# A change to a kernel

A Trainium2 kernel in raw Bass. Each change is traced through the code before it is run; then its result is given, and at the end why.

## The inputs

From the reference program:

~~~python
D_MODEL = 1024
BATCH = 1
SEQ = 256
DEPTH = 1
HEAD_DIM = 64
BRANCH_WIDTH = D_MODEL // 2
N_BRANCHES = 4
N_HEADS = BRANCH_WIDTH // HEAD_DIM
SSM_HEADS = N_HEADS
SSM_GROUPS = 2
SSM_STATE = 128
SSM_CONV = 4
SSM_CHUNK = 256
SSM_BC = SSM_GROUPS * SSM_STATE
SSM_CONV_DIM = BRANCH_WIDTH + 2 * SSM_BC
MOBA_BLOCK = 256
MOBA_TOPK = 3
MOBA_Q_CHUNK = 64
FOX_Q_BLOCK = 128
SWA_WINDOW = 128
SWA_KV_HEADS = 2
REL_BUCKETS = 32
REL_MAX_EXACT = REL_BUCKETS // 2
REL_MAX_DISTANCE = 1024
N_BIAS_HEADS = 2 * N_HEADS
D_FF = 256 * math.ceil(8 * D_MODEL / 3 / 256)
NORM_EPS = 1e-6
SPLIT_SIZES = (
    BRANCH_WIDTH,
    SSM_CONV_DIM,
    SSM_HEADS,
    3 * BRANCH_WIDTH,
    3 * BRANCH_WIDTH,
    N_HEADS,
    BRANCH_WIDTH,
    2 * SWA_KV_HEADS * HEAD_DIM,
    N_BRANCHES * D_MODEL,
)
D_IN_PROJ = sum(SPLIT_SIZES)
SPLIT_POINTS = [int(v) for v in np.cumsum(SPLIT_SIZES)[:-1]]
CHUNK = 64
Q_BLOCK = 128
N_MIX_HEADS = D_MODEL // HEAD_DIM
RWKV_DECAY_LORA = 64
def setup_inputs(seed=0):
    out = dict(first_inputs(seed))
    for name, value in second_inputs(seed + 1).items():
        if name != "x":
            out[name + "_2"] = value
    return out
def setup_inputs(seed=0):
    import zlib
    import numpy as np
    out = dict(_drawn_inputs(seed))
    spreads = {}
    factors = {'conv_b': 3.3,
     'sinks': 2.795,
     'rwkv_w2_2': 6.622,
     'rwkv_a0_2': 4.159,
     'rwkv_k_k_2': 118.866,
     'rwkv_k_a_2': 3.15,
     'rwkv_gn_g_2': 15.496,
     'rwkv_gn_b_2': 39.949,
     'mla_q_norm_g_2': 8.0,
     'mla_kv_norm_g_2': 8.0,
     'mla_q_qk_g_2': 8.0,
     'mla_k_qk_g_2': 8.0,
     'gdn_o_norm_g_2': 13.124,
     'ln_ffn_g_2': 3.564,
     'rwkv_r_k_2': 4.069}
    for name, (base, spread) in spreads.items():
        noise = np.random.default_rng([zlib.crc32(name.encode()), seed]).standard_normal(out[name].shape)
        drawn = base * np.exp(spread * noise) if base else spread * noise
        out[name] = jnp.asarray(drawn.astype(out[name].dtype))
    for name, factor in factors.items():
        out[name] = (out[name] * factor).astype(out[name].dtype)
    return out
~~~

## The kernel

This version passes the check below. Parts that the changes do not touch are left out, as marked.

~~~python
from contextlib import ExitStack
import concourse.bass as bass
from concourse import mybir
F32 = mybir.dt.float32
F32R = mybir.dt.float32r
I32 = mybir.dt.int32
ALU = mybir.AluOpType
ACT = mybir.ActivationFunctionType
AX_X = mybir.AxisListType.X
P = 128
S = 256
TT = S // P
D = 1024
KD = D // P
HD = 64
NH = 8
BW = 512
# ... lines 18 to 24 left out
MH, QK, NOPE, ROPE = 4, 96, 64, 32
# ... lines 26 to 41 left out
JOBS = [("in1", i, j) for i in range(11) for j in range(2)]
# ... lines 43 to 49 left out
JOB_AT = {j: k for k, j in enumerate(JOBS)}
SPLIT_IN2 = 3
SPLIT = ("in1", "branch", "out1", "ffn1", "down1", "out2", "ffn2", "down2")
PIECE = 2048
PIECES = [(n, i, j) for n, i, w in CHUNKS if n in SPLIT or (n == "in2" and i < SPLIT_IN2)
          for j in range(-(-w // PIECE))]
_first = PIECES.index(("out2", 0, 0))
PIECES[_first:_first + 4] = [("out2", i, j) for j in range(2) for i in range(2)]
# ... lines 58 to 64 stand in the diff
           ("q_norm", 2), ("kv_norm", 1), ("g_conv", 36), ("g_alog", 1), ("g_dtb", 1), ("o_norm", 1),
           ("q_qk", 96), ("k_qk", 96), ("w2a2", 384), ("g2", 384), ("uq", 768), ("ukv", 512),
           ("inv_freq", 16), ("strict", 128), ("incl", 128), ("levels", LEVELS * 128), ("blockones", 128), ("pair_rows", 384)]
CONSTS = [("ident", 128), ("causal", 256), ("ssd_mask", 384), ("mla_mask", 256), ("ones", 256)]
# ... lines 69 to 74 left out
    return out, at
PCOL, NP1 = columns(PARAMS)
# ... lines 77 to 83 stand in the diff
def weight_slots(kind, index):
    k = CHUNK_AT[kind, index]
# ... lines 86 to 91 left out
def ring(names, banks, start=0):
    return [(name, banks[(start + k) % len(banks)]) for k, name in enumerate(names)]
HIGH = [4, 5, 6, 7]
# ... lines 95 to 101 stand in the diff
FILLS += ring([("mla_ss",), ("lora", 0), ("lora", 1), ("lora", 2), ("lora", 3), ("rw_g", 0), ("rw_g", 1),
               ("mla_q", 0), ("mla_q", 1), ("mla_kv", 0), ("mla_kv", 1), ("kk_ss",)]
# ... lines 104 to 137 left out
def build(nc, x, weights, params, params2, consts, tables, rel_bias, norm_final, positions, table_dram, out):
    with ExitStack() as ctx:
        def sb(name, shape, dt=F32):
            return ctx.enter_context(nc.sbuf_tensor(name, shape, dt))
        sems = {}
        def sem(name):
            if name not in sems:
                sems[name] = ctx.enter_context(nc.semaphore(name))
            return sems[name]
# ... lines 147 to 150 left out
        def over(name, place, at, shape):
            return nc.alloc_sbuf_tensor_at(name, [P] + shape, F32R, offset=places[place] + 4 * at)
# ... lines 153 to 155 left out
        HN = placed("HN", [P, TT, D])
        HT = placed("HT", [P, KD, S])
        PRM = sb("PRM", [P, NP1])
        CST = sb("CST", [P, NC])
        NF = sb("NF", [P, D])
# ... lines 161 to 163 left out
        STAT = sb("STAT", [P, 64])
        SM8 = placed("SM8", [P, 1792])
        DECAY_PARTS = over("DECAY_PARTS", "SM8", 1280, [512])
# ... lines 167 to 170 left out
        ARENA = placed("ARENA", [P, 26112])
# ... lines 172 to 176 left out
        W_LOW = [[over(f"W_LOW{b}{i}", "ARENA", at, [PIECE]) for i, at in enumerate(ats)]
                 for b, ats in enumerate(((12288, 24064), (4096, 6144), (6912, 8960)))]
        HID1_HIGH, HID1_LOW = over("HID1_HIGH", "ARENA", 0, [FF1_KT, S]), over("HID1_LOW", "ARENA", 16384, [FF1_KT, S])
        HID2_HIGH, HID2_LOW = over("HID2_HIGH", "ARENA", 8192, [FF2_KT, S]), over("HID2_LOW", "ARENA", 16384, [FF2_KT, S])
        OUT2_PARTS = [(over(f"OUT2_HIGH{i}", "ARENA", a, [PIECE]), over(f"OUT2_LOW{i}", "ARENA", b, [PIECE]))
# ... lines 182 to 187 stand in the diff
            n = 1
            for v in shape:
                n *= v
            a = ARENA[:, at:at + n]
            if len(shape) == 2:
                a = a.rearrange("p (a b) -> p a b", a=shape[0])
            return a
        def prm(name, j=0, n=1):
            a = PCOL[name][0] + j
            return PRM[:, a:a + n]
# ... lines 198 to 204 left out
        def cst(name):
            a, b = CCOL[name]
            return CST[:, a:b]
# ... lines 208 to 211 left out
        ident = cst("ident")
# ... lines 213 to 216 left out
        XBC = area(8192, 8, S)
        CQ1, CK1 = area(10240, 4, S), area(11264, 4, S)
# ... lines 219 to 225 stand in the diff
        CB = area(20992, 2, 384)
        XDT = area(21760, TT, BW)
        SB_, PB_, PT_ = area(22784, 2, 384), area(23552, 2, 384), area(24320, 2, 384)
        YT_HIGH = [over(f"YT_HIGH{i}", "ARENA", at, [4, S]) for i, at in enumerate((8192, 9216))]
        YT_LOW = [over(f"YT_LOW{i}", "ARENA", at, [4, S]) for i, at in enumerate((16384, 22016))]
# ... lines 231 to 266 left out
        VM = area(19008, TT, MH * HD)
        SQQ = area(19520, 8, QK)
        QTm, KTm = area(20288, MH, S), area(21312, MH, S)
        COS, SIN, ROT = area(22336, TT, 16), area(22368, TT, 16), area(19520, 4, 128)
        YM = NF[:, 0:512].rearrange("p (t w) -> p t w", t=TT)
        YT2 = HT
        HF2 = area(24576, 2, 512)
        BK = [ctx.enter_context(nc.psum_tensor(f"bank{i}", [P, 512], F32)) for i in range(8)]
# ... lines 275 to 278 left out
        def fill_arrived(eng, name):
            eng.wait_ge(sem("fills_written"), FILL_AT[name] + 1)
            return bank_of(name)
        def fill_out(ins, name):
            ins.then_inc(sem(f"fill_out{FILLS[FILL_AT[name]][1]}"), 1)
        def wait_fill_out(eng, name):
            f = FILL_AT[name]
            eng.wait_ge(sem(f"fill_out{FILLS[f][1]}"), FILL_USES[f] + 1)
        def job_arrived(eng, job):
            eng.wait_ge(sem("jobs_written"), JOB_AT[job] + 1)
            return job_bank(job)
        def job_out(ins, job):
            ins.then_inc(sem(f"job_out{JOB_AT[job] % 4}"), 1)
        def wait_job_out(eng, job):
            j = JOB_AT[job]
            eng.wait_ge(sem(f"job_out{j % 4}"), j // 4 + 1)
# ... lines 295 to 315 left out
        def wait_piece_used(eng, k):
            kind, i, j = PIECES[k]
            if (kind, i) in TOKEN_CHUNKS and j == 0:
                eng.wait_ge(sem("first_halves"), TOKEN_CHUNKS.index((kind, i)) + 1)
            elif kind in ("ffn1", "ffn2", "in1", "in2"):
                eng.wait_ge(sem("jobs_written"), JOB_AT[kind, i, j] + 1)
            elif kind == "branch":
                eng.wait_ge(sem("jobs_written"), JOB_AT[kind, i, 2 * j + 1] + 1)
            elif kind in ("out1", "out2"):
                eng.wait_ge(sem("jobs_written"), JOB_AT[kind, i, 1] + 1)
# ... lines 326 to 335 left out
        def wait_gate_piece_used(eng, p):
            i, j = GATE_PIECES[p]
            if j == 3:
                eng.wait_ge(sem("jobs_written"), JOB_AT["gate", i, 1] + 1)
            else:
# ... lines 341 to 346 stand in the diff
        @block.sync
        def _(sp):
            for k, (kind, i, width) in enumerate(CHUNKS):
                if k >= NRING:
                    was, n = CHUNKS[k - NRING][0:2]
                    if (was, n, 0) in PIECE_AT:
                        sp.wait_ge(sem("pieces_split"), max(PIECE_AT[p] for p in PIECES if p[:2] == (was, n)) + 1)
                    else:
                        sp.wait_ge(sem("jobs_written"), max(JOB_AT[j] for j in JOBS if j[:2] == (was, n)) + 1)
# ... lines 356 to 382 left out
        NEGM, RSUM, RREC, ESINK = [STAT[:, 8 + 4 * i:12 + 4 * i].rearrange("p (u t) -> p u t", u=2) for i in range(4)]
# ... lines 384 to 394 left out
        def _(pe):
# ... lines 396 to 402 left out
            def open_fill(name):
                f = state["fill"]
                assert FILLS[f][0] == name, (FILLS[f], name)
                b = FILLS[f][1]
                if FILL_USES[f]:
                    pe.wait_ge(sem(f"fill_out{b}"), FILL_USES[f])
                return BK[b]
# ... lines 410 to 544 left out
            def row_of(h, n, sign):
                a = ident if sign > 0 else negident[:, :]
# ... lines 547 to 608 stand in the diff
                w = gate_parts(p)[0:2]
                for tt in range(TT):
                    if j == 0:
                        o = open_job(("gate", i, tt))
                        state["job"] += (1 if tt == 0 else -1)
                    else:
                        o = job_bank(("gate", i, tt))
                    ins = product3(o[:, :], [[part[:, k, tt * P:(tt + 1) * P] for k in (2 * j, 2 * j + 1)] for part in first],
                                   [[part[:, k, :] for k in range(2)] for part in w], first=(j == 0), last=(j == 3))
                    if j == 3:
                        close_job(ins)
                if j < 3:
                    ins.then_inc(sem("gate_pieces_read"), 1)
            for i in range(3, 10):
                wait_job_out(pe, ("in1", i, 0))
                wait_job_out(pe, ("in1", i, 1))
# ... lines 625 to 654 stand in the diff
                        o = open_job(("branch", i, 2 * dc + tt))
# ... lines 656 to 665 stand in the diff
                for b in range(4):
                    f = FILL_AT[fills, b]
                    pe.wait_ge(sem(f"fill_out{FILLS[f][1]}"), FILL_USES[f])
# ... lines 669 to 802 left out
            filler(0)
            for b in range(4):
# ... lines 805 to 811 stand in the diff
                if u > NU:
                    values(u - 1)
# ... lines 814 to 817 left out
                    if last:
                        close_fill(ins)
# ... lines 820 to 826 stand in the diff
            o = open_fill(("g_ss",))
            row_sums(o[:, 0:P], GSQ[0])
            close_fill(row_sums(o[:, P:2 * P], GSQ[1]))
# ... lines 830 to 849 left out
            for spots in head_pairs("by_b"):
                for o, n, m, c, h in spots:
                    pb, t = place(h)
                    pe.matmul(o[:, n * S:n * S + P], A3[pb:pb + HD, t, c * P:(c + 1) * P],
                              R3[pb:pb + HD, t, c * P:(c + 1) * P], start=True, stop=True)
                for q in range(2):
                    for o, n, m, c, h in spots:
                        pb, t = place(h)
# ... lines 858 to 871 left out
            for spots in head_pairs("by_k"):
                for o, n, m, c, h in spots:
                    pb, t = place(h)
# ... lines 875 to 901 left out
            def outputs(names, parts, state_q, state):
                for o, t, last in tile_slots(names):
                    for c in range(2):
                        for n, (a, b) in enumerate(parts):
                            for h in (2 * t, 2 * t + 1):
                                pb = HD * (h % 2)
# ... lines 908 to 915 left out
            def carried(name, keys):
                banks = open_halves((name, 0), (name, 1))
                for h in range(RH):
                    pb, t = place(h)
# ... lines 920 to 923 left out
            def inner_products(gs):
                banks = open_halves(("gqk", gs[0]), ("gqk", gs[1]))
                for n in range(2):
                    for o, g in zip(banks, gs):
                        m, c, h = PLACES[2 * g + n]
                        pb, t = place(h)
# ... lines 930 to 943 left out
            def rwkv_between(lv):
# ... lines 945 to 959 left out
                else:
# ... lines 961 to 967 left out
                    for spots in head_pairs("gkk"):
                        for q in range(2):
                            for o, n, m, c, h in spots:
                                pb, t = place(h)
# ... lines 972 to 977 left out
            def delta_between(lv):
                if lv == 1:
                    wait_fill_out(pe, ("sa", 0))
                    o = open_fill(("st",))
                    for h in range(RH):
                        pb, t = place(h)
# ... lines 984 to 1099 left out
            for h in range(RH):
                pb, t = place(h)
# ... lines 1102 to 1151 left out
        def _(act):
# ... lines 1153 to 1192 left out
            def scale_second(m):
                act.wait_ge(sem("token_scales"), 2 * TOKEN_NORMS[m] + 2)
                src, scale = (HN, TWO_SCALES[:, 1, 1:2]) if m == 2 else (X, RSTD[:, 1:2])
                act.activation(HN[:, 1, 512:D], src[:, 1, 512:D], ACT.Copy, scale=scale).then_inc(sem("hn1_second"), 1)
            def split_high(k):
                if k >= len(PIECES):
                    return
                kind, i, _ = PIECES[k]
                slot, turn = weight_slots(kind, i)
                act.wait_ge(sem(f"weights_in{slot}"), 16 * turn)
                if PIECES[k] == ("in2", 0, 0):
                    act.wait_ge(sem("hidden_split"), FF1_CHUNKS)
                elif PIECES[k] == ("in2", 0, 1):
                    fill_arrived(act, ("down1", 3))
                elif PIECES[k][0:2] in (("down1", 5), ("down2", 7)):
                    wait_piece_used(act, k - (3 if PIECES[k] in OWN_PARTS else 2))
                elif k >= 2 and kind != "out2":
                    wait_piece_used(act, k - 2)
                act.activation(piece_parts(k)[0], piece_source(k), ACT.Copy).then_inc(sem("pieces_high"), 1)
# ... lines 1212 to 1229 left out
            def gate_high(p):
                if p >= len(GATE_PIECES):
                    return
                slot, turn = weight_slots("gate", GATE_PIECES[p][0])
                act.wait_ge(sem(f"weights_in{slot}"), 16 * turn)
                if p >= 2:
                    wait_gate_piece_used(act, p - 2)
                high, _, src = gate_parts(p)
                act.activation(high, src, ACT.Copy).then_inc(sem("gate_high"), 1)
            def conv_tap(n, release=True):
# ... lines 1240 to 1252 left out
                if half and release:
                    act.wait_ge(sem("conv_tap"), n + 1)
                    act.sem_inc(sem(f"job_out{JOB_AT[job] % 4}"), 1)
# ... lines 1256 to 1270 left out
            def flat(t):
                return t.rearrange("p a b -> p (a b)")
# ... lines 1273 to 1293 left out
            act.activation(EALOG[0:NH, :], prm("a_log")[0:NH, :], ACT.Exp).then_inc(sem("a_ready"), 1)
# ... lines 1295 to 1310 left out
            def exps(u):
                br, h = ALL_UNITS[u]
# ... lines 1313 to 1322 stand in the diff
                    return
                if br == 3:
                    act.activation(ESINK[:, u % 2, :], NEGM[:, u % 2, :], ACT.Exp, bias=prm("sinks", h))
                for tt, (c0, c1) in enumerate(((0, P), (P, 384))):
                    ins = act.activation(p[:, c0:c1], s[:, c0:c1], ACT.Exp, bias=NEGM[:, u % 2, tt:tt + 1],
                                         scale=-1.0, accum_out=RSUM[:, u % 2, tt:tt + 1])
                ins.then_inc(sem("probs_ready"), 1)
            def take_probs_T(u):
                if ALL_UNITS[u][0] == 0:
# ... lines 1332 to 1382 stand in the diff
                    .then_inc(sem("operand_high"), 1)
            out1 = PIECE_AT["out1", 0, 0]
# ... lines 1385 to 1446 left out
            act.activation(levels[HD:P, 0:5, 0:HD], levels[HD:P, 0:5, HD:P], ACT.Copy).then_inc(sem("selectors_by_act"), 1)
# ... lines 1448 to 1639 left out
        def _(dve):
            steps = [0]
            def link(ins):
                steps[0] += 1
                ins.then_inc(sem("dve_steps"), 1)
                dve.wait_ge(sem("dve_steps"), steps[0])
            def bc(ap, shape):
                return ap.to_broadcast(shape)
            def flat(t):
                return t.rearrange("p a b -> p (a b)")
            def token_scale(m, tt):
# ... lines 1651 to 1672 left out
                dve.tensor_scalar(HN[:, tt, 0:n], src[:, tt, 0:n], scale, None, ALU.mult).then_inc(sem(f"hn{tt}_ready"), 1)
# ... lines 1674 to 1770 left out
            dve.tensor_scalar(DECAY, SPX[:, 0:S], EALOG[0:NH, :], -1.0, ALU.mult, ALU.mult).then_inc(sem("dt_ready"), 1)
# ... lines 1772 to 1799 left out
            def gate_low(p):
                if p >= len(GATE_PIECES):
                    return
                dve.wait_ge(sem("gate_high"), p + 1)
                high, low, src = gate_parts(p)
                dve.tensor_tensor(low, src, high.bitcast(F32), ALU.subtract).then_inc(sem("gate_split"), 1)
# ... lines 1806 to 1811 left out
            def bias_scores(u):
                br, h = ALL_UNITS[u]
                dve.wait_ge(sem("scores_written"), u + 1)
                if u >= 2:
                    dve.wait_ge(sem("probs_ready"), u - 1)
                o, s = BK[4 + u % 2], SB_[:, u % 2, :]
# ... lines 1818 to 1882 stand in the diff
                    job = ("branch", i, j)
                    if tt and (i, dc) != (3, 1):
                        split_low(PIECE_AT["branch", i, dc] + 2)
# ... lines 1886 to 1889 left out
                    if n >= 2:
                        dve.wait_ge(sem("mixed_by_pool"), n - 1)
# ... lines 1892 to 1898 stand in the diff
                operand_high_arrived()
                fill_out(dve.tensor_tensor(flat(OVER_HN[:, 2 * b:2 * b + 2, :]), bank_of(("mix_T", b))[:, :],
                                           flat(OVER_HT[:, 2 * b:2 * b + 2, :]).bitcast(F32), ALU.subtract), ("mix_T", b))
# ... lines 1902 to 1926 left out
            for c in range(FF1_CHUNKS):
# ... lines 1928 to 1938 left out
                dve.sem_inc(sem(f"job_out{JOB_AT['ffn1', c, 1] % 4}"), 1)
# ... lines 1940 to 1945 left out
            for b in range(4):
# ... lines 1947 to 1951 left out
                dve.tensor_tensor(HN[:, tt, cols], X[:, tt, cols], NF[:, cols], ALU.mult).then_inc(sem("x_gained"), 1)
# ... lines 1953 to 2025 left out
            dve.tensor_tensor(E3[:, :, :], GM[:, :, :], LW[:, :, :], ALU.subtract).then_inc(sem("decay_sums"), 1)
# ... lines 2027 to 2044 left out
            dve.tensor_scalar(QKSS, QKSS, 1.0 / QK, EPS, ALU.mult, ALU.add).then_inc(sem("qk_means"), 1)
# ... lines 2046 to 2247 left out
            def delta_between(lv):
# ... lines 2249 to 2267 left out
                elif lv == 4:
                    wait_fill_out(dve, ("gn_ss",))
                    dve.reciprocal(NROWS, NROWS).then_inc(sem("norm_rows"), 1)
# ... lines 2271 to 2296 left out
            dve.reciprocal(GROWS, GROWS).then_inc(sem("norm_rows"), 1)
# ... lines 2298 to 2325 left out
            dve.reciprocal(KROWS, KROWS).then_inc(sem("norm_rows"), 1)
# ... lines 2327 to 2330 left out
            for name, tiles in ((("o_r", 0), (0, 1)), (("o_r", 1), (2,))):
# ... lines 2332 to 2338 left out
                dve.sem_inc(sem(f"fill_out{FILLS[FILL_AT[name]][1]}"), 1)
            last_low(2)
            wait_piece_used(dve, PIECE_AT["out2", 1, 0])
# ... lines 2342 to 2360 left out
        def _(pool):
# ... lines 2362 to 2370 left out
            pool.dma_start(table_dram, PT_[0:2 * NH, 0, :].unsqueeze(1).to_broadcast([2 * NH, P, 384])).then_inc(sem("table_stored"), 16)
            pool.wait_ge(sem("table_stored"), 16)
            def load_bias(n):
                row, heads, at, used = BIAS_LOADS[n]
                if used:
                    pool.wait_ge(sem("scores_read"), used)
                diagonal = bass.AP(tensor=table_dram.tensor, offset=table_dram.offset + row * P * 384 + P - 1,
                                   ap=[[383, P], [P * 384, heads], [1, S]])
                pool.dma_start(HEAD_BIAS[:, at:at + heads, :], diagonal).then_inc(sem(f"bias_in{n}"), 16)
            load_bias(0)
            wait_fill_out(pool, ("cb", 0))
            wait_fill_out(pool, ("cb", 1))
# ... lines 2383 to 2393 stand in the diff
                    n = 4 * i + j - 4
                    wait_job_out(pool, ("branch", i, j))
                    mix = HN[:, tt, dc * 512:(dc + 1) * 512]
# ... lines 2397 to 2493 left out
        "gate": lambda i: k_tiles(splits["gate"][:, i * 512:(i + 1) * 512]),
        "branch": lambda i: k_tiles(a["w_branch"][0, i]),
# ... lines 2496 to 2549 left out
    after = np.where(key >= t, 0.0, NEG)
# ... lines 2551 to 2570 left out
~~~

## The check

Each version is built for the chip and then run in the instruction-level simulator with its race detector on. The run must end, and the outputs must be finite and agree with the reference within bounds. A version can fail by a data race, a semaphore race, a deadlock, NaN or inf, wrong values, a read of memory that it has not written, or a refusal by the build. The simulator fills memory that was never written with NaN and refuses most reads of bytes that still belong to an earlier tile. The race detector takes semaphore waits and drains, with what follows from them, as order. Queue order serves between TensorE's matmuls and transposes, except in the row-tile case below; on another engine it does not order a compute instruction's write after an earlier compute instruction's read, whatever the distance. It also counts as data races, when nothing orders them, two engines on one PSUM bank and 32-partition quadrant, reads included; two matmuls from different row tiles of one tiling mode into one bank and quadrant; and two Pool instructions in which different Q7 cores both read or both write the same 16 partitions, the cores being counted from each operand's start partition. A wait on an engine's compute instruction covers its earlier compute instructions. Most reads of SBUF or PSUM bytes last written under another tensor's name are refused, padding included.

## Change 1, to the kernel above

~~~diff
--- before.py
+++ after.py
@@ -58,7 +58,7 @@
 PIECE_AT = {p: k for k, p in enumerate(PIECES)}
 GATE_PIECE = 2 * 512
 GATE_PIECES = [(i, j) for i in range(8) for j in range(4)]
-BIAS_LOADS = [(0, 8, 0, 0), (8, 4, 0, 20), (12, 4, 4, 24)]
+BIAS_LOADS = [(0, 8, 0, 0), (8, 2, 0, 20), (12, 2, 2, 20), (10, 2, 4, 24), (14, 2, 6, 24)]
 PARAMS = [("norm_mix", 8), ("norm_ffn", 8), ("ln_mix", 8), ("ln_ffn", 8), ("conv_w", 32), ("conv_b", 8),
           ("ssm_norm", 4), ("dt_bias", 1), ("a_log", 1), ("forget_bias", 1), ("sinks", 8), ("d_skip", 8)]
 PARAMS2 = [("mu", 11), ("w0", 3), ("a0", 3), ("k_k", 3), ("k_a", 3), ("r_k", 3), ("gn_g", 3), ("gn_b", 3),
@@ -77,7 +77,9 @@
 P2COL, NP2 = columns(PARAMS2)
 CCOL, NC = columns(CONSTS)
 TCOL, NT = columns(TABLES)
-UNITS = [(b, h) for b in (2, 0, 1, 3) for h in range(NH)]
+UNITS = [(b, h) for b, heads in ((2, range(NH)), (0, range(NH)), (1, range(NH)), (3, (0, 5, 1, 4, 2, 7, 3, 6)))
+         for h in heads]
+NP = len(UNITS) // 2
 TWO_PI_A, TWO_PI_B, TWO_PI_C = 6.28125, 0.0019340515136718750, 1.2556659146e-06
 ROUND = 12582912.0
 E_HALF = 0.6065306597126334
@@ -95,7 +97,7 @@
 ALL8 = [4, 5, 6, 7, 0, 1, 2, 3]
 FILLS = norm_fills(0) + [(("table",), 4)]
 FILLS += [(("dt_T",), 5), (("xs_T", 0), 6), (("xs_T", 1), 7), (("cb", 0), 4), (("cb", 1), 5)]
-FILLS += [(("y_T", i, b), 4 + 2 * (i % 2) + b) for i in range(4) for b in range(2)]
+FILLS += [(("y_T", 0, b), JOB_AT["gate", 6, b] % 4) for b in range(2)]
 FILLS += [(("mix_T", b), 4 + b) for b in range(4)]
 FILLS += norm_fills(1) + [(("down1", b), 4 + b) for b in range(4)]
 FILLS += norm_fills(2)
@@ -182,6 +184,7 @@
                       for i, (a, b) in enumerate(((3584, 5632), (7680, 22016), (15872, 17920), (19968, 22016)))]
         OWN_PARTS = {("down1", 5, 0): (over("DOWN1_HIGH", "HT", 0, [PIECE]), over("DOWN1_LOW", "ARENA", 22016, [PIECE])),
                      ("down2", 7, 1): (over("DOWN2_HIGH", "HT", 0, [PIECE]), over("DOWN2_LOW", "HN", 0, [PIECE])),
+                     ("branch", 0, 1): (over("BRANCH_HIGH", "ARENA", 14336, [PIECE]), over("BRANCH_LOW", "HT", 0, [PIECE])),
                      ("in2", 0, 0): (over("LATENT_HIGH", "ARENA", 5632, [PIECE]), over("LATENT_LOW", "ARENA", 7680, [PIECE])),
                      ("in2", 0, 1): (over("KEY_HIGH", "ARENA", 0, [1280]), over("KEY_LOW", "ARENA", 1280, [1280]))}
         def area(at, *shape):
@@ -219,7 +222,7 @@
         BQ1, BK1 = area(12288, 4, S), area(13312, 4, S)
         DQ1, DK1 = area(14336, 4, S), area(15360, S)
         CV1, BV1, DV1 = area(15616, TT, BW), area(16640, TT, BW), area(17664, TT, P)
-        YB = [HN[:, 0, :].rearrange("p (t w) -> p t w", t=TT)] + [area(17920 + 1024 * i, TT, BW) for i in range(3)]
+        YB = [HN[:, 0, :].rearrange("p (t w) -> p t w", t=TT)] + [area(17920 + 1024 * i, 4, S) for i in range(3)]
         SILZ = HN[:, 1, :].rearrange("p (t w) -> p t w", t=TT)
         HEAD_BIAS = HT
         GATE_HIGH = [over(f"GATE_HIGH{i}", "ARENA", 8192 + GATE_PIECE * i, [2, 512]) for i in range(2)]
@@ -341,6 +344,12 @@
                 eng.wait_ge(sem("gate_pieces_read"), 3 * i + j + 1)
         def attention_units(n):
             return sum(1 for b, _ in ALL_UNITS[:n] if b != 0)
+        def state_units(n):
+            return n - attention_units(n)
+        def group(u):
+            return u // 2 if u < NU else NP + u - NU
+        def probsT_bank(u):
+            return BK[4 if u == NU - 1 else 6]
         ALL_UNITS = UNITS + [(4, h) for h in range(MH)]
         NU = len(UNITS)
         block = ctx.enter_context(nc.Block())
@@ -547,62 +556,92 @@
                 return a[0:NH, h:h + 1].to_broadcast([NH, n])
             def both_parts(h, n, sign):
                 return PICK[0 if sign > 0 else 1][:, h:h + 1].to_broadcast([P, n])
-            def scores(u):
+            def operands(u):
                 br, h = ALL_UNITS[u]
-                if u >= 2:
-                    pe.wait_ge(sem("scores_read"), u - 1)
-                o = BK[4 + u % 2]
-                if br == 0:
-                    a = DECAY_PARTS[:, 0:S]
-                    for (c0, c1, s0) in ((0, S, 0), (S, 384, P)):
-                        pe.matmul(o[:, c0:c1], both_parts(h, P, 1), a[:, s0:S], start=True, stop=False)
-                        ins = pe.matmul(o[:, c0:c1], a[:, s0:s0 + P], both_parts(h, c1 - c0, -1),
-                                        start=False, stop=True)
-                    ins.then_inc(sem("scores_written"), 1)
-                    return
-                pb, t = HD * (h % 2), h // 2
                 if br == 4:
-                    q, k = QTm[0:QK, h, :], KTm[0:QK, h, :]
-                elif br == 3:
-                    pb, t = HD * (h // 4), h % 4
-                    q, k = DQ1[pb:pb + HD, t, :], DK1[pb:pb + HD, :]
-                else:
-                    Q, K = (CQ1, CK1) if br == 2 else (BQ1, BK1)
-                    q, k = Q[pb:pb + HD, t, :], K[pb:pb + HD, t, :]
+                    return QTm[0:QK, h, :], KTm[0:QK, h, :]
+                if br == 3:
+                    pb = HD * (h // 4)
+                    return DQ1[pb:pb + HD, h % 4, :], DK1[pb:pb + HD, :]
+                Q, K = (CQ1, CK1) if br == 2 else (BQ1, BK1)
+                pb = HD * (h % 2)
+                return Q[pb:pb + HD, h // 2, :], K[pb:pb + HD, h // 2, :]
+            def scores(units):
+                br = ALL_UNITS[units[0]][0]
                 for (c0, c1, q0) in ((0, P, 0), (P, 384, P)):
                     n = c1 - c0
-                    ins = pe.matmul(o[:, c0:c1], q[:, q0:q0 + P], k[:, 0:n], start=True, stop=(br != 2))
+                    for u in units:
+                        q, k = operands(u)
+                        ins = pe.matmul(BK[4 + u % 2][:, c0:c1], q[:, q0:q0 + P], k[:, 0:n], start=True, stop=(br != 2))
+                        if c0 and br != 2:
+                            ins.then_inc(sem("scores_written"), 1)
                     if br == 2:
                         cum = DECAY_PARTS[:, S:2 * S]
-                        pe.matmul(o[:, c0:c1], cum[:, q0:q0 + P], both_parts(h, n, 1), start=False, stop=False)
-                        ins = pe.matmul(o[:, c0:c1], both_parts(h, P, -1), cum[:, 0:n], start=False, stop=True)
+                        for u in units:
+                            o, h = BK[4 + u % 2], ALL_UNITS[u][1]
+                            pe.matmul(o[:, c0:c1], cum[:, q0:q0 + P], both_parts(h, n, 1), start=False, stop=False)
+                            ins = pe.matmul(o[:, c0:c1], both_parts(h, P, -1), cum[:, 0:n], start=False, stop=True)
+                            if c0:
+                                ins.then_inc(sem("scores_written"), 1)
+            def state_scores(u):
+                o, h, a = BK[4 + u % 2], ALL_UNITS[u][1], DECAY_PARTS[:, 0:S]
+                for (c0, c1, s0) in ((0, S, 0), (S, 384, P)):
+                    pe.matmul(o[:, c0:c1], both_parts(h, P, 1), a[:, s0:S], start=True, stop=False)
+                    ins = pe.matmul(o[:, c0:c1], a[:, s0:s0 + P], both_parts(h, c1 - c0, -1), start=False, stop=True)
                 ins.then_inc(sem("scores_written"), 1)
+            def pair_scores(p):
+                if p:
+                    pe.wait_ge(sem("scores_read"), 2 * p)
+                if UNITS[2 * p][0]:
+                    scores((2 * p, 2 * p + 1))
+                else:
+                    state_scores(2 * p)
+                    state_scores(2 * p + 1)
             def probs_T(u):
                 if ALL_UNITS[u][0] == 0:
                     return
-                pe.wait_ge(sem("probs_ready"), u + 1)
+                if u < NU:
+                    pe.wait_ge(sem("probs_normed"), attention_units(u + 1))
+                else:
+                    pe.wait_ge(sem("probs_ready"), u + 1)
                 n = attention_units(u)
-                if n:
+                if n and u != NU - 1:
                     pe.wait_ge(sem("probsT_by_act"), n)
                 for j in range(3):
-                    ins = pe.transpose(BK[6][:, j * P:(j + 1) * P], PB_[:, u % 2, j * P:(j + 1) * P], ident)
+                    ins = pe.transpose(probsT_bank(u)[:, j * P:(j + 1) * P], PB_[:, u % 2, j * P:(j + 1) * P], ident)
                 ins.then_inc(sem("probsT_written"), 1)
-            def values(u):
-                br, h = ALL_UNITS[u]
-                if br == 0:
-                    pe.wait_ge(sem("mix_by_pool"), u + 1 - attention_units(u + 1))
-                else:
-                    pe.wait_ge(sem("probsT_by_act"), attention_units(u + 1))
-                if u >= 1:
-                    pe.wait_ge(sem("heads_done"), u)
-                V, a = {0: (XDT, h * HD), 1: (BV1, h * HD), 2: (CV1, h * HD), 3: (DV1, (h // 4) * HD),
-                        4: (VM, h * HD)}[br]
-                o = BK[7][:, (u % 2) * P:(u % 2 + 1) * P]
+            def token_values(o, u, V, a):
                 pt = PT_[:, u % 2, :]
                 pe.matmul(o[:, 0:HD], pt[:, 0:P], V[:, 0, a:a + HD], start=True, stop=True)
                 pe.matmul(o[:, HD:2 * HD], pt[:, P:2 * P], V[:, 0, a:a + HD], start=True, stop=False)
-                pe.matmul(o[:, HD:2 * HD], pt[:, 2 * P:3 * P], V[:, 1, a:a + HD], start=False, stop=True)\
+                return pe.matmul(o[:, HD:2 * HD], pt[:, 2 * P:3 * P], V[:, 1, a:a + HD], start=False, stop=True)
+            def values(u):
+                pe.wait_ge(sem("probsT_by_act"), attention_units(u + 1))
+                pe.wait_ge(sem("heads_done"), group(u))
+                token_values(BK[7][:, (u % 2) * P:(u % 2 + 1) * P], u, VM, ALL_UNITS[u][1] * HD)\
                     .then_inc(sem("heads_written"), 1)
+            def pair_values(p):
+                br, units = UNITS[2 * p][0], (2 * p, 2 * p + 1)
+                if br == 0:
+                    pe.wait_ge(sem("mix_by_pool"), state_units(2 * p + 2))
+                else:
+                    pe.wait_ge(sem("probsT_by_act"), attention_units(2 * p + 2))
+                if p:
+                    pe.wait_ge(sem("heads_done"), p)
+                o = BK[7][:, 0:S]
+                if br == 0:
+                    for u in units:
+                        ins = token_values(o[:, (u % 2) * P:(u % 2 + 1) * P], u, XDT, UNITS[u][1] * HD)
+                    ins.then_inc(sem("heads_written"), 1)
+                    return
+                V = {1: BV1, 2: CV1, 3: DV1}[br]
+                for n, (c0, k0, k1) in enumerate(((0, 0, S), (P, S, 384))):
+                    for u in units:
+                        h = UNITS[u][1]
+                        a, pb = HD * (h // 4 if br == 3 else h), HD * (h % 2)
+                        ins = pe.matmul(o[pb:pb + HD, c0:S], V[:, n, a:a + HD], PT_[:, u % 2, k0:k1],
+                                        start=(n == 0), stop=(n == 1))
+                ins.then_inc(sem("heads_written"), 1)
             def gate_piece(p):
                 i, j = GATE_PIECES[p]
                 pe.wait_ge(sem("gate_split"), p + 1)
@@ -625,30 +664,38 @@
             for name in (("xs_T", 0), ("xs_T", 1), ("cb", 0), ("cb", 1)):
                 wait_fill_out(pe, name)
             pe.wait_ge(sem("rows_ready"), 1)
-            for u in range(NU + 1):
-                if u < NU:
-                    scores(u)
-                if u >= 1:
-                    probs_T(u - 1)
-                if u < NU:
-                    gate_piece(u)
-                if u >= 1:
-                    values(u - 1)
-            def branch_T(i):
-                if i == 0:
-                    pe.wait_ge(sem("ya_ready"), 2)
-                    pe.wait_ge(sem("heads_done"), NU)
+            def branch_T():
+                pe.wait_ge(sem("ya_ready"), 2)
+                for tt in range(TT):
+                    wait_job_out(pe, ("gate", 6, tt))
                 for b in range(2):
-                    o = open_fill(("y_T", i, b))
+                    o = open_fill(("y_T", 0, b))
                     for j in range(2):
                         for tt in range(TT):
                             k = 2 * b + j
                             ins = pe.transpose(o[:, j * S + tt * P:j * S + (tt + 1) * P],
-                                               YB[i][:, tt, k * P:(k + 1) * P], ident)
+                                               YB[0][:, tt, k * P:(k + 1) * P], ident)
                     close_fill(ins)
+            for p in range(NP):
+                pair_scores(p)
+                if p:
+                    probs_T(2 * p - 2)
+                gate_piece(2 * p)
+                if p:
+                    probs_T(2 * p - 1)
+                if p == NP - 1:
+                    branch_T()
+                gate_piece(2 * p + 1)
+                if p:
+                    pair_values(p - 1)
+            probs_T(NU - 2)
+            probs_T(NU - 1)
             def branch_product(i):
-                wait_fill_out(pe, ("y_T", i, 0))
-                wait_fill_out(pe, ("y_T", i, 1))
+                if i:
+                    pe.wait_ge(sem("y_split"), i)
+                else:
+                    wait_fill_out(pe, ("y_T", 0, 0))
+                    wait_fill_out(pe, ("y_T", 0, 1))
                 for dc in range(2):
                     w = split_piece("branch", i, dc)
                     for tt in range(TT):
@@ -656,10 +703,9 @@
                         close_job(product3(o[:, :], [[part[:, k, tt * P:(tt + 1) * P] for k in range(4)]
                                                      for part in (YT_HIGH[i % 2], YT_LOW[i % 2])],
                                            [[part[:, k, :] for k in range(4)] for part in w]))
-            branch_T(0)
+                    if i == 0 and dc == 0:
+                        pair_values(NP - 1)
             for i in range(4):
-                if i < 3:
-                    branch_T(i + 1)
                 branch_product(i)
             def down(kind, high, low, nk, ready, fills):
                 o = [bank_of((fills, b)) for b in range(4)]
@@ -805,7 +851,8 @@
                 wait_fill_out(pe, ("mla_T", b))
             for u in range(NU, NU + MH + 1):
                 if u < NU + MH:
-                    scores(u)
+                    pe.wait_ge(sem("scores_read"), u - 1)
+                    scores((u,))
                 if u > NU:
                     probs_T(u - 1)
                 filler(u - NU + 1)
@@ -820,7 +867,7 @@
             pe.wait_ge(sem("norm_rows"), 1)
             spread_rows([("kk_r", 0), ("kk_r", 1)], KROWS)
             f_job("in2", 5, 1)
-            pe.wait_ge(sem("heads_done"), NU + MH)
+            pe.wait_ge(sem("heads_done"), NP + MH)
             head_sums([("bonus", 0), ("bonus", 1)], T3, "rw_squares", 2)
             f_job("in2", 6, 0)
             pe.wait_ge(sem("gdn_squares"), 2)
@@ -1313,10 +1360,11 @@
                 act.wait_ge(sem("scores_read"), u + 1)
                 if u >= 2:
                     if ALL_UNITS[u - 2][0] == 0:
-                        act.wait_ge(sem("mix_by_pool"), u - 1 - attention_units(u - 1))
+                        act.wait_ge(sem("mix_by_pool"), state_units(u - 1))
                     else:
                         act.wait_ge(sem("probsT_written"), attention_units(u - 1))
-                    act.wait_ge(sem("heads_done"), u - 1)
+                if u >= NU + 2:
+                    act.wait_ge(sem("heads_done"), group(u) - 1)
                 s, p = SB_[:, u % 2, :], PB_[:, u % 2, :]
                 if br == 0:
                     act.activation(p, s, ACT.Exp).then_inc(sem("probs_ready"), 1)
@@ -1332,51 +1380,62 @@
                     return
                 act.wait_ge(sem("probsT_written"), attention_units(u + 1))
                 if u >= 2:
-                    act.wait_ge(sem("heads_written"), u - 1)
-                act.activation(PT_[:, u % 2, :], BK[6][:, 0:384], ACT.Copy).then_inc(sem("probsT_by_act"), 1)
+                    act.wait_ge(sem("heads_written"), group(u) if u < NU + 2 else group(u) - 1)
+                act.activation(PT_[:, u % 2, :], probsT_bank(u)[:, 0:384], ACT.Copy).then_inc(sem("probsT_by_act"), 1)
             def take_gate(i, tt):
                 o = job_arrived(act, ("gate", i, tt))
                 job_out(act.activation(GT[:, tt, i * 512:(i + 1) * 512], o[:, :], ACT.Tanh, scale=0.5), ("gate", i, tt))
             act.wait_ge(sem("table_stored"), 16)
-            for u in range(NU + 1):
-                if u < NU:
-                    exps(u)
-                if u >= 1:
-                    take_probs_T(u - 1)
-                if u == 18:
+            for p in range(NP):
+                gate_high(2 * p + 1)
+                if p:
+                    take_probs_T(2 * p - 2)
+                exps(2 * p)
+                if p >= 2:
+                    take_gate(*divmod(p - 2, 2))
+                if p:
+                    take_probs_T(2 * p - 1)
+                exps(2 * p + 1)
+                if p == 11:
                     act.wait_ge(sem("ya_gated"), 1)
                     for tt in range(TT):
                         act.activation(SQ1[:, tt, :], YB[0][:, tt, :], ACT.Square,
                                        accum_out=SUMSQ[:, tt:tt + 1]).then_inc(sem("ya_sums"), 1)
-                if u == 20:
+                if p == 13:
                     root(1, MEANSQ, RMS, "ya_means", "ya_roots")
-                if u == 26:
-                    act.wait_ge(sem("heads_done"), 24)
+                gate_high(2 * p + 2)
+                if p == 14:
+                    act.wait_ge(sem("heads_done"), 12)
                     split_high(PIECE_AT["branch", 0, 0])
-                gate_high(u + 1)
-                i, tt = divmod(u - 4, 4)
-                if u >= 4 and tt < TT:
-                    take_gate(i, tt)
+            def y_high(i):
+                if i == 0:
+                    wait_gate_piece_used(act, 30)
+                    for b in range(2):
+                        o = fill_arrived(act, ("y_T", 0, b))
+                        for j in range(2):
+                            ins = act.activation(YT_HIGH[0][:, 2 * b + j, :], o[:, j * S:(j + 1) * S], ACT.Copy,
+                                                 scale=prm("ssm_norm", 2 * b + j))
+                        ins.then_inc(sem("y_high"), 1)
+                    return
+                if i == 1:
+                    wait_gate_piece_used(act, 31)
+                else:
+                    job_arrived(act, ("branch", i - 2, 3))
+                act.wait_ge(sem("heads_done"), {1: 12, 2: 4, 3: 16}[i])
+                act.activation(flat(YT_HIGH[i % 2]), flat(YB[i]), ACT.Copy).then_inc(sem("y_high"), 1)
+            y_high(0)
+            take_probs_T(NU - 2)
+            take_probs_T(NU - 1)
+            split_high(PIECE_AT["branch", 0, 1])
+            y_high(1)
+            take_gate(7, 0)
             take_gate(7, 1)
             act.dma_start(P2[:, 0:NP2], params2).then_inc(sem("params2_in"), 16)
-            act.wait_ge(sem("heads_done"), NU)
-            def take_y_T(i):
-                for b in range(2):
-                    o = fill_arrived(act, ("y_T", i, b))
-                    if i >= 2:
-                        job_arrived(act, ("branch", i - 2, 3))
-                    for j in range(2):
-                        ins = act.activation(YT_HIGH[i % 2][:, 2 * b + j, :], o[:, j * S:(j + 1) * S], ACT.Copy,
-                                             scale=prm("ssm_norm", 2 * b + j) if i == 0 else 1.0)
-                    ins.then_inc(sem("y_high"), 1)
-            take_y_T(0)
-            split_high(PIECE_AT["branch", 0, 1])
-            take_y_T(1)
             for i in range(4):
                 split_high(PIECE_AT["branch", i, 0] + 2)
                 split_high(PIECE_AT["branch", i, 0] + 3)
                 if i < 2:
-                    take_y_T(i + 2)
+                    y_high(i + 2)
             for b in range(4):
                 o = fill_arrived(act, ("mix_T", b))
                 act.activation(flat(OVER_HT[:, 2 * b:2 * b + 2, :]), o[:, :], ACT.Copy)\
@@ -1818,65 +1877,95 @@
                 if br == 0:
                     dve.tensor_tensor(s, o[:, 0:384], cst("ssd_mask"), ALU.add).then_inc(sem("scores_read"), 1)
                     return
-                m = {1: HEAD_BIAS[:, h, :], 2: cst("causal"), 3: HEAD_BIAS[:, h, :], 4: cst("mla_mask")}[br]
+                m = {1: HEAD_BIAS[:, h, :], 2: cst("causal"), 3: HEAD_BIAS[:, (0, 1, 4, 5, 2, 3, 6, 7).index(h), :],
+                     4: cst("mla_mask")}[br]
                 init = NSINK[:, h:h + 1] if br == 3 else 3e38
                 dve.tensor_tensor_reduce(s[:, 0:P], o[:, 0:P], m[:, P:S], -1.0, init, ALU.add, ALU.min,
                                          NEGM[:, u % 2, 0:1])
                 dve.tensor_tensor_reduce(s[:, P:384], o[:, P:384], m, -1.0, init, ALU.add, ALU.min,
                                          NEGM[:, u % 2, 1:2]).then_inc(sem("scores_read"), 1)
-            def finish_head(u):
-                br, h = ALL_UNITS[u]
-                dve.wait_ge(sem("heads_written"), u + 1)
-                o = BK[7][:, (u % 2) * P:(u % 2 + 1) * P].rearrange("p (t w) -> p t w", t=TT)
-                y = (YM if br == 4 else YB[br])[:, :, h * HD:(h + 1) * HD]
+            def normalise(u):
+                br, h = UNITS[u]
                 if br == 0:
-                    dve.tensor_tensor(y, o, y, ALU.add).then_inc(sem("heads_done"), 1)
                     return
+                dve.wait_ge(sem("probs_ready"), u + 1)
                 if br == 3:
                     link(dve.tensor_tensor(RSUM[:, u % 2, :], RSUM[:, u % 2, :], ESINK[:, u % 2, :], ALU.add))
                 link(dve.reciprocal(RREC[:, u % 2, :], RSUM[:, u % 2, :]))
-                dve.tensor_tensor(y, o, bc(RREC[:, u % 2, :].unsqueeze(2), [P, TT, HD]), ALU.mult)\
+                for tt, (c0, c1) in enumerate(((0, P), (P, 384))):
+                    ins = dve.tensor_scalar(PB_[:, u % 2, c0:c1], PB_[:, u % 2, c0:c1], RREC[:, u % 2, tt:tt + 1], None,
+                                            ALU.mult)
+                ins.then_inc(sem("probs_normed"), 1)
+            def finish_pair(p):
+                dve.wait_ge(sem("heads_written"), p + 1)
+                o = BK[7][:, 0:S]
+                for u in (2 * p, 2 * p + 1):
+                    br, h = UNITS[u]
+                    pb = HD * (h % 2)
+                    if br == 0:
+                        y = YB[0][:, :, h * HD:(h + 1) * HD]
+                        ins = dve.tensor_tensor(y, o[:, (u % 2) * P:(u % 2 + 1) * P].rearrange("p (t w) -> p t w", t=TT), y,
+                                                ALU.add)
+                    elif br == 3:
+                        ins = dve.tensor_copy(YB[br][pb:pb + HD, h // 2, :], o[pb:pb + HD, :])
+                    elif u % 2:
+                        ins = dve.tensor_copy(YB[br][:, h // 2, :], o)
+                ins.then_inc(sem("heads_done"), 1)
+            def finish_head(u):
+                h = ALL_UNITS[u][1]
+                dve.wait_ge(sem("heads_written"), group(u) + 1)
+                o = BK[7][:, (u % 2) * P:(u % 2 + 1) * P].rearrange("p (t w) -> p t w", t=TT)
+                link(dve.reciprocal(RREC[:, u % 2, :], RSUM[:, u % 2, :]))
+                dve.tensor_tensor(YM[:, :, h * HD:(h + 1) * HD], o, bc(RREC[:, u % 2, :].unsqueeze(2), [P, TT, HD]), ALU.mult)\
                     .then_inc(sem("heads_done"), 1)
-            def normalise_ssd(u):
-                if u == 17:
-                    dve.wait_ge(sem("heads_done"), 16)
+            def normalise_ssd(p):
+                if p == 10:
+                    dve.wait_ge(sem("heads_done"), 8)
                     dve.scalar_tensor_tensor(out=flat(YB[0]), in0=flat(YB[0]), scalar=0.5, in1=flat(SILZ), op0=ALU.mult,
                                              op1=ALU.mult).then_inc(sem("ya_gated"), 1)
-                elif u == 19:
+                elif p == 12:
                     dve.wait_ge(sem("ya_sums"), 2)
                     dve.tensor_scalar(MEANSQ, SUMSQ, 1.0 / BW, EPS, ALU.mult, ALU.add).then_inc(sem("ya_means"), 1)
-                elif u == 21:
+                elif p == 14:
                     dve.wait_ge(sem("ya_roots"), 1)
                     link(dve.reciprocal(RSTD, RMS))
                     for tt in range(TT):
                         dve.tensor_scalar(YB[0][:, tt, :], YB[0][:, tt, :], RSTD[:, tt:tt + 1], None, ALU.mult)\
                             .then_inc(sem("ya_ready"), 1)
-            for u in range(NU + 1):
-                if u in (16, 24, 28):
-                    dve.wait_ge(sem(f"bias_in{(16, 24, 28).index(u)}"), 16)
-                if u < NU:
-                    bias_scores(u)
-                gate_low(u + 1)
-                if u >= 1:
-                    finish_head(u - 1)
-                if u >= 17:
-                    normalise_ssd(u)
-                if u == 27:
+            for p in range(NP):
+                for n in {8: (0,), 12: (1, 2), 14: (3, 4)}.get(p, ()):
+                    dve.wait_ge(sem(f"bias_in{n}"), 16)
+                bias_scores(2 * p)
+                bias_scores(2 * p + 1)
+                gate_low(2 * p + 1)
+                if p >= 2:
+                    finish_pair(p - 2)
+                normalise(2 * p)
+                normalise_ssd(p)
+                normalise(2 * p + 1)
+                gate_low(2 * p + 2)
+                if p == 14:
                     split_low(PIECE_AT["branch", 0, 0])
-            def take_y_T(i):
-                for b in range(2):
-                    o = fill_arrived(dve, ("y_T", i, b))
-                    dve.wait_ge(sem("y_high"), 2 * i + b + 1)
-                    for j in range(2):
-                        k = 2 * b + j
-                        ins = dve.scalar_tensor_tensor(out=YT_LOW[i % 2][:, k, :], in0=o[:, j * S:(j + 1) * S],
-                                                       scalar=prm("ssm_norm", k) if i == 0 else 1.0,
-                                                       in1=YT_HIGH[i % 2][:, k, :].bitcast(F32),
-                                                       op0=ALU.mult, op1=ALU.subtract)
-                    fill_out(ins, ("y_T", i, b))
-            take_y_T(0)
+            def y_low(i):
+                if i == 0:
+                    for b in range(2):
+                        o = fill_arrived(dve, ("y_T", 0, b))
+                        dve.wait_ge(sem("y_high"), b + 1)
+                        for j in range(2):
+                            k = 2 * b + j
+                            ins = dve.scalar_tensor_tensor(out=YT_LOW[0][:, k, :], in0=o[:, j * S:(j + 1) * S],
+                                                           scalar=prm("ssm_norm", k), in1=YT_HIGH[0][:, k, :].bitcast(F32),
+                                                           op0=ALU.mult, op1=ALU.subtract)
+                        fill_out(ins, ("y_T", 0, b))
+                    return
+                dve.wait_ge(sem("y_high"), i + 2)
+                dve.tensor_tensor(flat(YT_LOW[i % 2]), flat(YB[i]), flat(YT_HIGH[i % 2]).bitcast(F32), ALU.subtract)\
+                    .then_inc(sem("y_split"), 1)
+            y_low(0)
+            finish_pair(NP - 2)
             split_low(PIECE_AT["branch", 0, 1])
-            take_y_T(1)
+            finish_pair(NP - 1)
+            y_low(1)
             for i in range(4):
                 for j in range(4):
                     dc, tt = divmod(j, 2)
@@ -1892,7 +1981,7 @@
                     job_out(dve.scalar_tensor_tensor(out=TMP[:, n % 2, :] if i else mix, in0=g, scalar=1.0,
                                                      in1=o[:, :], op0=ALU.add, op1=ALU.mult), job)
                 if i < 2:
-                    take_y_T(i + 2)
+                    y_low(i + 2)
             split_low(PIECE_AT["out1", 0, 1])
             fill_arrived(dve, ("mix_T", 3))
             for b in range(4):
@@ -2383,11 +2472,11 @@
             for u, (br, h) in enumerate(UNITS):
                 if br == 0:
                     pool.wait_ge(sem("probs_ready"), u + 1)
-                    pool.wait_ge(sem("heads_written"), u - 1)
+                    pool.wait_ge(sem("heads_written"), group(u))
                     pool.tensor_tensor(PT_[:, u % 2, :], PB_[:, u % 2, :], CB[:, h // 4, :], ALU.mult)\
                         .then_inc(sem("mix_by_pool"), 1)
-            load_bias(1)
-            load_bias(2)
+            for n in range(1, 5):
+                load_bias(n)
             for i in range(1, 4):
                 for j in range(4):
                     dc, tt = divmod(j, 2)
~~~

### Trace

1. The hunks, in order.
- `BIAS_LOADS`: five loads into `HEAD_BIAS` (= `HT`), `bias_in0..4`.
- `UNITS`: branch 3 ordered 0,5,1,4,2,7,3,6; `NP` = 16.
- `FILLS`: two `y_T` fills, in the banks of gate jobs (6,0), (6,1).
- `OWN_PARTS`: `BRANCH_HIGH` at ARENA 14336..16384, `BRANCH_LOW` over `HT`.
- `YB[1..3]` become [4, S].
- `group`, `probsT_bank` (`BK[4]` for unit 31).
- PE: paired scores, `pair_values` into `BK[7]`, new loop, `probs_normed`, `y_split`; MLA counts.
- ACT: `heads_done` wait dropped below unit 34, paired loop, `y_high`.
- DVE: `normalise`, `finish_pair`, `y_low`.
- Pool: `group(u)`, loads 1..4.

2. Bias slots. Rows 8..15 are heads 0..7. Heads 0,1 land in slots 0,1; heads 4,5 in 2,3; heads 2,3 in 4,5; heads 6,7 in 6,7, matching `(0, 1, 4, 5, 2, 3, 6, 7).index(h)`. Units 24..27 (heads 0,5,1,4) read slots 0,3,1,2 after `bias_in1`, `bias_in2` at p=12; units 28..31 read 4,7,5,6 after the waits at p=14. Slots 0..3 are overwritten at `scores_read` 20, slots 4..7 at 24, when branch 1 has read them.

3. Do two row tiles share a bank in `scores`? Even units write `BK[4]`, odd units `BK[5]`. Branches 1, 2: `pb = HD * (h % 2)` gives 0, 64. Branch 3: `HD * (h // 4)` for (0,5), (1,4), (2,7), (3,6) gives 0, 64 each time. Each bank sees one 64-row tile. `scores_written` rises on a unit's last matmul, after which PE writes only the other bank. `scores_read >= 2 * p` frees both banks for pair p.

4. Values in `pair_values`. `PT_` holds keys0×q0, keys0×q1, keys1×q1. n=0 writes columns 0:256 from `V[:, 0]`; n=1 adds columns 128:256 from `V[:, 1]`. Does the second `start=True` clear the first head's bits? The Trainium skill, PSUM — Partial Sum Buffer, states that the clearing covers only the quadrants written, and that groups in different quadrants are independent. Outputs start at 0 and 64; branch 3 pairs have `h % 2` = (0,1), (1,0), (0,1), (1,0). Head h lands at tile `h // 2`, partitions `HD * (h % 2)`, feature 64h, as the old transpose gave. All eight heads of each `YB[i]` are written. `ins` is always assigned in `finish_pair`.

5. The dropped `heads_done` wait in `exps`. `exps(u)` overwrites `RSUM`, `ESINK`, `PB_`, touched by `normalise(u-2)`. It waits `probsT_written` for u-2, whose transposes waited `probs_normed`. For u=16: `mix_by_pool` 7 follows `heads_written`, past pair 3. `normalise(u)` rewrites `RREC` after `probs_ready >= u + 1`, which follows the same chain. Both `link` calls order the DVE reads.

6. `PT_` and `BK[6]`, `BK[7]`. `take_probs_T(2)` waits `heads_written` 1 (pair 0 read); unit 16 waits 8; unit 30 waits 15. Pool unit 8 waits 4, unit 15 waits 7. `pair_values(p)` waits `heads_done >= p`, the DVE read of pair p-1. `probs_T(31)` skips `probsT_by_act` but targets `BK[4]`, last read by `bias_scores(30)`, which precedes `normalise(31)` on DVE; `probs_normed` 24 covers it.

7. Does the loop cycle? Trip p on PE needs: `gate_low(2p)` (DVE end of p-1), `normalise(2p-2)`, `normalise(2p-1)` (DVE p-1), `gate_low(2p+1)` (after `gate_high(2p+1)`, first on ACT trip p, needing piece 2p-1), `take_probs_T(2p-1)` (needs `heads_written` p-1, from PE p-1), `finish_pair(p-2)` (DVE p, needs PE p-1). At p=5, `exps(10)` needs Pool unit 8, which needs `heads_written` 4 from PE trip 4. Gate (i,0) closes in trip 2i+1 and is taken at 2i+2. The SSD chain runs DVE 10, ACT 11, DVE 12, ACT 13, DVE 14, PE 15. `branch_T` needs `take_gate(6,1)`, on ACT trip 15 after `take_probs_T(28)` and `exps(30)`, both fed by PE work issued before it. Every edge points backwards.

8. The tail. ACT: `y_high(0)`, takes 30, 31, `split_high(0,1)`, `y_high(1)`, gates 7. DVE: `y_low(0)`, `finish_pair(14)`, `split_low(0,1)`, `finish_pair(15)`. PE: `probs_T(30)`, `probs_T(31)`, jobs (0,0), (0,1) after both `y_T` fills are out, `pair_values(15)` (needs `heads_done` 15, takes to 24), then dc=1. Jobs (0,0), (0,1) come four jobs after gate (6,·), so they reuse those banks, freed by `wait_fill_out`. Jobs (0,2), (0,3) need gates 7 taken, which wait on nothing later. `y_high` counts 2, 3, 4, 5 match `i + 2`; `y_split` i matches `branch_product(i)`. `heads_done` 12, 4, 16 close branches 1, 2, 3. JOBS lines 43 to 49 are left out.

9. Overlays.
- `BRANCH_HIGH` covers `DQ1`, `DK1`, most of `CV1`. ACT writes it after `take_probs_T(31)`, whose `probsT_written` wait covers PE's earlier scores.
- `BRANCH_LOW` overwrites `HEAD_BIAS` on DVE, which read it in `bias_scores(31)`; queue order does not serve. It subtracts the high part, produced on ACT after `probs_normed` 24, which covers that read. The body of `split_low` is left out. `finish_pair(14)` alone would not cover unit 31, so this rests on the `pieces_high` count that `split_high` raises.
- `YT_HIGH[0]`, `[1]` cover `GATE_HIGH[0]`, `[1]`: waits on pieces 30, 31. `gate_low` reads precede those via `gate_split`.
- `YT_LOW[0]` (16384..17408) covers `BV1`; ACT waited `heads_done` 12 before raising `y_high`.
- `YT_LOW[1]` (22016..23040) reaches `SB_` slot 0, read by `exps(30)`, before `y_high` 3.
- `W_LOW` at 24064 covers `PB_`, `PT_`; the next `split_low` calls follow `finish_pair(15)` and its `heads_written` 16.

10. Removed waits. ACT's `heads_done NU` is gone: `split_high` of (1,0) waits job (0,1) and is two pieces after (0,0); (1,1) waits job (0,3), after `pair_values(15)` on PE. `y_high(2)` waits job (0,3), `y_high(3)` job (1,3); PE had waited on the `y_low` readers. `mix_T` in banks 4..7 comes after branch jobs that follow `y_split` 1, hence `finish_pair(15)`. The places of `W_HIGH`, `SQ1`, `P2`, `TMP` are left out.

11. MLA counts. `group(32)` = 16: `values(32)` waits `heads_done` 16, `finish_head(32)` waits 17. `take_probs_T(33)` waits 17, `values(32)`, issued a trip before `probs_T(33)`; unit 34 waits 17, unit 35 waits 18. `exps(34)` waits `heads_done` 17. The total is 20 = `NP + MH`.

12. Operands and semaphores. PSUM is read by DVE and ACT only, one PSUM input each, copies on matching partitions; the outputs of the scores and values matmuls are at most 256 columns. `probs_normed` and `y_split` have DVE alone as producer; each bias DMA has its own semaphore.

13. Weighing. No printed line gives a race, a cycle or a wrong index. The riskiest new access is `BRANCH_LOW` over `HEAD_BIAS`, closed by the chain from `pe.wait_ge(sem("probs_normed"), attention_units(u + 1))` through `take_probs_T(NU - 1)` to `split_high(PIECE_AT["branch", 0, 1])`. The remaining risk is a race in overlays whose places are left out. The version is expected to pass.

Verdict before the run: it passes the check (chance of passing: 77 in 100).

### Result

The version passed the check. It also gave the right result on a Trainium2 chip.

## Why change 1 passed

A near version failed with a data race:

~~~text
PsumBankConflict: PSUM bank conflict (core 0): PE WRITE(bank7) and the earlier DVE READ(bank7) both use PSUM bank 7, partitions 0-31, and nothing orders them: the earlier instruction is DVE instruction #145 and engine PE is only synchronized with DVE instructions through #144.
Prior Instruction I-8936 : DVE TensorCopy wait:S[heads_written]>=1 out=[dt.float32@ARENA_set+18944:[[26112, 128], [1, 256]]] in=[dt.float32@bank7_set:[[512, 128], [1, 256]]]  update:S[heads_done]++1
[cut]
~~~

From that version to this one:

~~~diff
--- before.py
+++ after.py
@@ -627,7 +627,7 @@
                 else:
                     pe.wait_ge(sem("probsT_by_act"), attention_units(2 * p + 2))
-                if p >= 2:
-                    pe.wait_ge(sem("heads_done"), p - 1)
-                o = BK[7][:, (p % 2) * S:(p % 2 + 1) * S]
+                if p:
+                    pe.wait_ge(sem("heads_done"), p)
+                o = BK[7][:, 0:S]
                 if br == 0:
                     for u in units:
@@ -1899,5 +1899,5 @@
             def finish_pair(p):
                 dve.wait_ge(sem("heads_written"), p + 1)
-                o = BK[7][:, (p % 2) * S:(p % 2 + 1) * S]
+                o = BK[7][:, 0:S]
                 for u in (2 * p, 2 * p + 1):
                     br, h = UNITS[u]
~~~

The tightest place is PSUM bank 7, which PE writes in `pair_values` and DVE reads in `finish_pair`. The deciding rule is in the Trainium skill, PSUM — Partial Sum Buffer: two engines on one bank and 32-partition quadrant collide even at disjoint columns, so a guard by address is not enough. The message agrees.

The near version alternated halves, `BK[7][:, (p % 2) * S:(p % 2 + 1) * S]`, and waited only `if p >= 2`. So `pair_values(1)` had no wait on `heads_done`. The prior instruction waits `heads_written>=1` and writes 256 columns at ARENA 18944 = 17920 + 1024, which is `YB[2]`: the copy in `finish_pair(0)`. The PE write is cut from the message, but the code fixes it: `pair_values(0)` precedes that copy and `pair_values(2)` waited `heads_done >= 1`, which leaves `pair_values(1)` into columns 256:512. The latest DVE instruction that PE has waited for by then is `gate_low(5)`, through the `gate_split` wait in `gate_piece(5)`; it stands directly before `finish_pair(0)` on DVE trip 2, which fits #144 and #145 in the message.

Here `pe.wait_ge(sem("heads_done"), p)` holds every write of pair p until the copy of pair p-1 has completed. It forms no cycle: `finish_pair(p - 1)` waits `heads_written >= p`, raised by PE's previous `pair_values`, and the DVE work ahead of it rests on PE work issued before `pair_values(p)`. In the earlier kernel the two 128-column parts of `BK[7]` were guarded by `pe.wait_ge(sem("heads_done"), u)`. The chip run of this version was right; no chip run of the near version is shown.

The trace in hindsight. The forecast was right. Step 6 decided it: `pair_values(p)` waits `heads_done >= p`, though step 13 ranked `BRANCH_LOW` as riskier than bank 7.

Step 9 is false at "`finish_pair(14)` alone would not cover unit 31": it waits `heads_written` 15, raised by `pair_values(14)`, which PE issues after `gate_piece(31)` has waited `gate_split` 32; that count comes from `gate_low(31)`, which follows `bias_scores(31)` on DVE. Step 3 holds at "Each bank sees one 64-row tile"; it omits that banks 4 and 5 also take 128-row `both_parts` matmuls in branches 2 and 0, which are not 64-row tiles.

Steps 8, 9 and 10 rested on left-out lines (`JOBS`, `split_low`, places of `W_HIGH`); the pass settles those for the race detector.

To carry over. When a change lets PE write one half of a PSUM bank while DVE reads the other half, check that what PE has waited for covers the completion of the immediately preceding read of that bank (by its own count or, for example, that of a later DVE compute instruction); different columns in the same bank and quadrant do not separate two engines.
